# A change to a kernel

A Trainium2 kernel in Tile. Each change is traced through the code before it is run; then its result is given, and at the end why.

## The reference

~~~python
import jax, jax.numpy as jnp
from jax import lax
import numpy as np
D_MODEL = 1024
BATCH = 1
SEQ = 512
DEPTH = 1
N_RET_HEADS = 8
RET_HEAD_DIM = D_MODEL // N_RET_HEADS
RET_WIDTH = N_RET_HEADS * RET_HEAD_DIM
RET_CHUNK = 128
ROPE_BASE = 10000.0
CONV_WIDTH = D_MODEL
CONV_GROUPS = 8
CONV_K = 3
FFN_HIDDEN = -(-8 * D_MODEL // (3 * 256)) * 256
EPS = 1e-6
N_MOD = 6
IN_SPLITS = [RET_WIDTH, RET_WIDTH, RET_WIDTH, RET_WIDTH,
             CONV_WIDTH, CONV_WIDTH, CONV_WIDTH,
             D_MODEL, D_MODEL]
IN_COLS = sum(IN_SPLITS)
kernel_name = "hybrid_retention_shortconv_block"
def rmsnorm(x, g):
    xf = x.astype(jnp.float32)
    y = xf * lax.rsqrt(jnp.mean(xf * xf, axis=-1, keepdims=True) + EPS)
    return (y * g.astype(jnp.float32)).astype(x.dtype)
def head_layernorm(y):
    yf = y.astype(jnp.float32)
    mu = jnp.mean(yf, axis=-1, keepdims=True)
    var = jnp.mean((yf - mu) ** 2, axis=-1, keepdims=True)
    return ((yf - mu) * lax.rsqrt(var + EPS)).astype(y.dtype)
def modulate(h, shift, scale):
    return h * (1.0 + scale[:, None, :]) + shift[:, None, :]
def rope(t, cos, sin):
    t1, t2 = jnp.split(t, 2, axis=-1)
    out = jnp.concatenate([t1 * cos - t2 * sin, t1 * sin + t2 * cos], axis=-1)
    return out.astype(t.dtype)
def retention_chunkwise(q, k, v, log_gamma):
    B, S, H, d = q.shape
    N = S // RET_CHUNK
    def to_chunks(t):
        return t.reshape(B, N, RET_CHUNK, H, t.shape[-1]).transpose(0, 3, 1, 2, 4)
    qc, kc, vc = to_chunks(q), to_chunks(k), to_chunks(v)
    idx = jnp.arange(RET_CHUNK, dtype=jnp.float32)
    rel = idx[:, None] - idx[None, :]
    lg = log_gamma[:, None, None]
    dmask = jnp.where(rel >= 0, jnp.exp(lg * jnp.maximum(rel, 0.0)), 0.0)
    scores = jnp.einsum('bhncd,bhnmd->bhncm', qc, kc) * dmask[None, :, None]
    inner = jnp.einsum('bhncm,bhnme->bhnce', scores, vc)
    zeta = jnp.exp(log_gamma[:, None] * (RET_CHUNK - 1 - idx)[None, :])
    kv = jnp.einsum('bhncd,bhnce->bhnde', kc * zeta[None, :, None, :, None], vc)
    chunk_decay = jnp.exp(log_gamma * RET_CHUNK)[None, :, None, None]
    def step(R, kv_n):
        return R * chunk_decay + kv_n, R
    _, R_prev = lax.scan(step, jnp.zeros_like(kv[:, :, 0]), kv.transpose(2, 0, 1, 3, 4))
    R_prev = R_prev.transpose(1, 2, 0, 3, 4)
    xi = jnp.exp(log_gamma[:, None] * (idx + 1.0)[None, :])
    cross = jnp.einsum('bhncd,bhnde->bhnce', qc, R_prev) * xi[None, :, None, :, None]
    out = inner + cross
    return out.transpose(0, 2, 3, 1, 4).reshape(B, S, H, vc.shape[-1])
def setup_inputs(seed: int = 0) -> dict:
    key = jax.random.key(seed)
    ks = jax.random.split(key, 20)
    D = D_MODEL
    nrm = lambda k, shape, fan_in, s=1.0: s * jax.random.normal(k, shape, jnp.float32) * fan_in ** -0.5
    x = jax.random.normal(ks[0], (BATCH, SEQ, D), jnp.float32)
    c = jax.random.normal(ks[1], (BATCH, D), jnp.float32)
    positions = jnp.broadcast_to(jnp.arange(SEQ, dtype=jnp.int32)[None, :], (BATCH, SEQ))
    return {
        "x": x,
        "c": c,
        "positions": positions,
        "ada_w": nrm(ks[2], (DEPTH, D, N_MOD * D), D, 0.1),
        "ada_b": 0.02 * jax.random.normal(ks[3], (DEPTH, N_MOD * D), jnp.float32),
        "norm_mix_g": 1.0 + 0.02 * jax.random.normal(ks[4], (DEPTH, D), jnp.float32),
        "w_in": nrm(ks[5], (DEPTH, D, IN_COLS), D),
        "conv_w": nrm(ks[6], (DEPTH, CONV_K, CONV_WIDTH), CONV_K),
        "ret_w_out": nrm(ks[7], (DEPTH, RET_WIDTH, D), RET_WIDTH),
        "conv_w_out": nrm(ks[8], (DEPTH, CONV_WIDTH, D), CONV_WIDTH),
        "mix_w_out": nrm(ks[9], (DEPTH, D, D), D),
        "norm_ffn_g": 1.0 + 0.02 * jax.random.normal(ks[10], (DEPTH, D), jnp.float32),
        "ffn_w_gate": nrm(ks[11], (DEPTH, D, FFN_HIDDEN), D),
        "ffn_w_up": nrm(ks[12], (DEPTH, D, FFN_HIDDEN), D),
        "ffn_w_down": nrm(ks[13], (DEPTH, FFN_HIDDEN, D), FFN_HIDDEN),
        "final_norm_g": 1.0 + 0.02 * jax.random.normal(ks[14], (D,), jnp.float32),
    }
def reference(x, c, positions, ada_w, ada_b, norm_mix_g, w_in, conv_w, ret_w_out,
              conv_w_out, mix_w_out, norm_ffn_g, ffn_w_gate, ffn_w_up, ffn_w_down,
              final_norm_g):
    B, S, D = x.shape
    H, d = N_RET_HEADS, RET_HEAD_DIM
    log_gamma = jnp.log(1.0 - 2.0 ** (-5.0 - jnp.arange(H, dtype=jnp.float32)))
    inv_freq = 1.0 / (ROPE_BASE ** (jnp.arange(0, d, 2, dtype=jnp.float32) / d))
    ang = positions.astype(jnp.float32)[..., None] * inv_freq
    cos, sin = jnp.cos(ang)[:, :, None, :], jnp.sin(ang)[:, :, None, :]
    split_pts = list(np.cumsum(IN_SPLITS)[:-1])
    cs = jax.nn.silu(c)
    for l in range(DEPTH):
        mod = cs @ ada_w[l] + ada_b[l]
        sh_m, sc_m, gt_m, sh_f, sc_f, gt_f = jnp.split(mod, N_MOD, axis=-1)
        h = modulate(rmsnorm(x, norm_mix_g[l]), sh_m, sc_m)
        proj = h @ w_in[l]
        q, k, v, g_ret, b_cv, c_cv, u_cv, g_a, g_b = jnp.split(proj, split_pts, axis=-1)
        q = rope(q.reshape(B, S, H, d), cos, sin)
        k = rope(k.reshape(B, S, H, d), cos, sin) * (d ** -0.5)
        v = v.reshape(B, S, H, d)
        y_ret = head_layernorm(retention_chunkwise(q, k, v, log_gamma)).reshape(B, S, RET_WIDTH)
        y_a = (jax.nn.silu(g_ret) * y_ret) @ ret_w_out[l]
        u = c_cv * u_cv
        u_pad = jnp.pad(u, ((0, 0), (CONV_K - 1, 0), (0, 0)))
        w = conv_w[l]
        conv = u_pad[:, 0:S] * w[0]
        for tap in range(1, CONV_K):
            conv = conv + u_pad[:, tap:tap + S] * w[tap]
        y_b = (b_cv * conv) @ conv_w_out[l]
        merged = jax.nn.sigmoid(g_a) * y_a + jax.nn.sigmoid(g_b) * y_b
        x = x + gt_m[:, None, :] * (merged @ mix_w_out[l])
        h = modulate(rmsnorm(x, norm_ffn_g[l]), sh_f, sc_f)
        f = (jax.nn.silu(h @ ffn_w_gate[l]) * (h @ ffn_w_up[l])) @ ffn_w_down[l]
        x = x + gt_f[:, None, :] * f
    return rmsnorm(x, final_norm_g)
_drawn_inputs = setup_inputs
def setup_inputs(seed=0):
    import zlib
    import numpy as np
    out = dict(_drawn_inputs(seed))
    spreads = {}
    factors = {'ada_b': 3.287,
     'norm_mix_g': 8.0,
     'ret_w_out': 2.746,
     'norm_ffn_g': 64.0,
     'final_norm_g': 8.292}
    for name, (base, spread) in spreads.items():
        noise = np.random.default_rng([zlib.crc32(name.encode()), seed]).standard_normal(out[name].shape)
        drawn = base * np.exp(spread * noise) if base else spread * noise
        out[name] = __import__('jax').numpy.asarray(drawn.astype(out[name].dtype))
    for name, factor in factors.items():
        out[name] = (out[name] * factor).astype(out[name].dtype)
    return out
~~~

## The kernel

This version passes the check below.

~~~python
import math
from contextlib import ExitStack
import numpy as np
import concourse.bass as bass
import concourse.tile as tile
from concourse import mybir
from concourse.masks import make_identity
from concourse._compat import with_exitstack
F32 = mybir.dt.float32
F32R = mybir.dt.float32r
BF16 = mybir.dt.bfloat16
I32 = mybir.dt.int32
AF = mybir.ActivationFunctionType
ALU = mybir.AluOpType
AX = mybir.AxisListType
P = 128
S = 512
D = 1024
H = 8
KT = D // P
NT = S // P
FFN = 2816
NF = FFN // P
EPS = 1e-6
TWOPI = 2.0 * math.pi
MAGIC = 1.5 * 2.0**23
HALF = 0.4999999
COL = {n: i * D for i, n in enumerate(("q", "k", "v", "g", "b", "c", "u", "ga", "gb"))}
ADA = {n: i * D for i, n in enumerate(("sh_m", "sc_m", "gt_m", "sh_f", "sc_f", "gt_f"))}
def inv_two_pi_parts():
    from fractions import Fraction
    rest = Fraction("0.15915494309189533576888376337251436203445964574045644874766734405889679763")
    parts = []
    for _ in range(5):
        m, e = math.frexp(float(rest))
        p = math.ldexp(round(m * 4096), e - 12)
        parts.append(p)
        rest -= Fraction(p)
    return parts
class InTurn:
    def __init__(self, tc, engine):
        self.tc, self.engine, self.strict, self.last = tc, engine, False, None
    def __getattr__(self, name):
        op = getattr(self.engine, name)
        def run(*args, **kw):
            if self.strict and self.last is not None:
                with self.tc.issue_after(self.last.ins):
                    self.last = op(*args, **kw)
            else:
                self.last = op(*args, **kw)
            return self.last
        return run
@with_exitstack
def block_kernel(ctx, tc, x, c, positions, ada_w, ada_b, norm_mix_g, w_in, conv_w, ret_w_out,
                 conv_w_out, mix_w_out, norm_ffn_g, ffn_w_gate, ffn_w_up, ffn_w_down,
                 final_norm_g, inv_freq, decay, out):
    nc = tc.nc
    pe, vec, act, pool = (InTurn(tc, e) for e in (nc.tensor, nc.vector, nc.scalar, nc.gpsimd))
    mm, transpose = pe.matmul, pe.transpose
    cp = ctx.enter_context(tc.tile_pool(name="cp", bufs=1))
    hp = ctx.enter_context(tc.tile_pool(name="hp", bufs=1))
    wp = ctx.enter_context(tc.tile_pool(name="wp", bufs=4))
    tp = ctx.enter_context(tc.tile_pool(name="tp", bufs=32))
    sp = ctx.enter_context(tc.tile_pool(name="sp", bufs=4))
    ps = ctx.enter_context(tc.tile_pool(name="ps", bufs=4, space=bass.MemoryType.PSUM))
    def slot(name, dt=F32, shape=None):
        return tp.tile(shape or [P, S], dt, tag="slot", name=name)
    def scr(name, dt=F32, shape=None):
        return tp.tile(shape or [P, S], dt, tag="scr", bufs=12, name=name)
    def misc(name, dt=F32):
        return tp.tile([P, S], dt, tag="misc", bufs=6, name=name)
    def acc(name):
        return ps.tile([P, S], F32, tag="acc", bufs=4, name=name)
    def aux(name, shape=None):
        return ps.tile(shape or [P, S], F32, tag="aux", bufs=2, name=name)
    def pv(name):
        return ps.tile([P, S], F32, tag="pv", bufs=2, name=name)
    def load_raw(src, k0, nk, n0, nn, name):
        t = wp.tile([P, nk, nn], F32, tag="raw", bufs=3, name=name)
        with tc.issue_after(load_raw.last.ins):
            load_raw.last = nc.sync.dma_start(
                t, src[k0 * P:(k0 + nk) * P, n0:n0 + nn].rearrange("(k p) n -> p k n", p=P))
        return t
    def split(view, shape, name, eng=None):
        hi = wp.tile(shape, F32R, tag="hi", name=name + "_h")
        act.copy(hi, view)
        lo = wp.tile(shape, F32R, tag="lo", name=name + "_l")
        (eng or vec).tensor_tensor(lo, view, hi.bitcast(F32), ALU.subtract)
        return hi, lo
    def split_act(src, name, hi=None, lo=None, eng=None):
        hi = slot(name + "_h", F32R) if hi is None else hi
        lo = slot(name + "_l", F32R) if lo is None else lo
        act.copy(hi, src)
        (eng or vec).tensor_tensor(lo, src, hi.bitcast(F32), ALU.subtract)
        return hi, lo
    def mm3(o, wh, wl, xh, xl, first, last):
        mm(o, lhsT=wl, rhs=xh, start=first, stop=False)
        mm(o, lhsT=wh, rhs=xl, start=False, stop=False)
        mm(o, lhsT=wh, rhs=xh, start=False, stop=last)
    small = nc.gpsimd
    rows = cp.tile([P, P], F32, name="rows")
    vec.memset(rows, 0.0)
    R_ADA, R_GM, R_GF, R_CW = 0, 48, 56, 64
    small.dma_start(rows[0:48], ada_b.rearrange("o (r p) -> (o r) p", p=P))
    small.dma_start(rows[48:56], norm_mix_g.rearrange("o (r p) -> (o r) p", p=P))
    small.dma_start(rows[56:64], norm_ffn_g.rearrange("o (r p) -> (o r) p", p=P))
    small.dma_start(rows[64:88], conv_w.rearrange("o t (r p) -> (o t r) p", p=P))
    ident = cp.tile([P, P], F32, name="ident")
    make_identity(nc, ident)
    eps_t = cp.tile([P, 1], F32, name="eps_t")
    nc.gpsimd.memset(eps_t, EPS)
    ones32 = cp.tile([P, P], F32, name="ones32")
    nc.gpsimd.memset(ones32, 1.0)
    blk = cp.tile([P, P], F32, name="blk")
    nc.gpsimd.memset(blk, 0.0)
    nc.gpsimd.memset(blk[0:64, 0:64], 1.0)
    nc.gpsimd.memset(blk[64:128, 64:128], 1.0)
    HS = S // 2
    c_sb = cp.tile([P, KT], F32, name="c_sb")
    nc.sync.dma_start(c_sb, c.rearrange("o (p k) -> (o p) k", p=P))
    small = nc.gpsimd
    ivf = cp.tile([P, 1], F32, name="ivf")
    small.dma_start(ivf, inv_freq.rearrange("(f o) -> f o", o=1))
    posi = cp.tile([P, HS], I32, name="posi")
    for i in range(2):
        small.dma_start(posi[64 * i:64 * i + 64],
                        positions[0, HS * i:HS * (i + 1)].partition_broadcast(64))
    x2 = x[0].rearrange("(t p) (h n) -> t h p n", p=P, n=S)
    cs = cp.tile([P, KT], F32, name="cs")
    act.activation(cs, c_sb, AF.Silu)
    warm = cp.tile([P, 1], F32, name="warm")
    with tc.issue_after(act.last.ins):
        act.activation(warm, eps_t, AF.Sqrt)
    blkr = cp.tile([P, P], F32R, name="blkr")
    act.copy(blkr, blk)
    onesr = cp.tile([P, P], F32R, name="onesr")
    act.copy(onesr, ones32)
    vecs = []
    def rows_by_feature():
        tr = aux("tr_rows")
        transpose(tr[:, 0:P], rows, ident)
        vecs.append(cp.tile([P, P], F32, name="vecs"))
        act.copy(vecs[0], tr[:, 0:P])
    aw = ada_w[0].rearrange("(p k) n -> p k n", p=P)
    aw6 = ada_w[0].rearrange("(p k) (s n) -> p k s n", p=P, n=D)
    def ada_sum(pieces, n, name):
        a = sp.tile([P, n], F32, tag="adaacc", bufs=2, name=f"acc_{name}")
        for k, piece in enumerate(pieces):
            m = n // len(piece)
            for i, w in enumerate(piece):
                o = a[:, i * m:(i + 1) * m]
                if k == 0:
                    vec.tensor_scalar_mul(o, w, cs[:, 0:1])
                else:
                    vec.scalar_tensor_tensor(o, w, cs[:, k:k + 1], o, ALU.mult, ALU.add)
        return a
    mod = {}
    for f in ("m", "f"):
        mod["a_" + f] = cp.tile([P, KT], F32, name="a_" + f)
        mod["s_" + f] = cp.tile([P, KT], F32, name="s_" + f)
    ada_raw = {}
    ADA_PE = (0,)
    def ada_load(f, j, n):
        s0 = 0 if f == "m" else 3
        cols = slice(j * P, (j + n) * P)
        pieces = []
        if f == "m":
            raw = wp.tile([P, KT, 2, P], F32, tag="raw", bufs=3, name=f"ada_{f}{j}")
            for k in range(0, KT, 4):
                for i in range(2):
                    load_raw.last = nc.sync.dma_start(raw[:, k:k + 4, i],
                                                      aw6[:, k:k + 4, s0 + i, cols])
            pieces = [[raw[:, k].rearrange("p s n -> p (s n)")] for k in range(KT)]
        else:
            for k in range(0, KT, 4):
                raw = wp.tile([P, 4, 2, n * P], F32, tag="raw", bufs=3, name=f"ada_{f}{j}_{k}")
                for i in range(2):
                    load_raw.last = nc.sync.dma_start(raw[:, :, i], aw6[:, k:k + 4, s0 + i, cols])
                pieces += [[raw[:, q].rearrange("p s n -> p (s n)")] for q in range(4)]
        ada_raw[f, j] = pieces
    def mod_vecs(f, j, n):
        pieces = ada_raw.pop((f, j))
        pt = aux(f"mod_{f}{j}")
        if f == "m" and j in ADA_PE:
            for i in range(2):
                for k in range(KT):
                    mm(pt[:, i:i + 1], lhsT=pieces[k][0][:, i * P:(i + 1) * P], rhs=cs[:, k:k + 1],
                       start=k == 0, stop=k == KT - 1)
        else:
            a = ada_sum(pieces, 2 * n * P, f"{f}{j}")
            for i in range(2 * n):
                mm(pt[:, i:i + 1], lhsT=a[:, i * P:(i + 1) * P], rhs=ones32[:, 0:1],
                   start=True, stop=True)
        if not vecs:
            rows_by_feature()
        r0 = R_ADA + ADA["sc_" + f] // P + j
        r1 = R_ADA + ADA["sh_" + f] // P + j
        g0 = (R_GM if f == "m" else R_GF) + j
        av = mod["a_" + f][:, j:j + n]
        vec.tensor_tensor(av, pt[:, n:2 * n], vecs[0][:, r0:r0 + n], ALU.add)
        vec.scalar_tensor_tensor(av, av, 1.0, vecs[0][:, g0:g0 + n], ALU.add, ALU.mult)
        vec.tensor_tensor(mod["s_" + f][:, j:j + n], pt[:, 0:n], vecs[0][:, r1:r1 + n], ALU.add)
    def half_ss(part, s, h, name):
        junk = sp.tile([P, S], BF16, tag="junk", bufs=2, name=f"{name}_j{h}")
        act.activation(junk, part, AF.Square, accum_out=s[:, h:h + 1])
    def row_rstd(s, name):
        r = sp.tile([P, 1], F32, tag="rr", name=name + "_r")
        vec.tensor_tensor(r, s[:, 0:1], s[:, 1:2], ALU.add)
        act.activation(r, r, AF.Sqrt, scale=1.0 / D, bias=eps_t)
        vec.reciprocal(r, r)
        return r
    ang, angh, ah = misc("ang"), misc("angh", F32R), misc("ah")
    fr, fy, ft = misc("fr"), misc("fy"), misc("ft")
    ivp = inv_two_pi_parts()
    def to_frac(o, a, scale, n):
        pool.tensor_scalar(fy[:, 0:n], a, scale, MAGIC, ALU.mult, ALU.add)
        yield pool.tensor_scalar(fy[:, 0:n], fy[:, 0:n], 1.0, -MAGIC, ALU.mult, ALU.add)
        if scale != 1.0:
            pool.tensor_scalar(o, a, scale, 0.0, ALU.mult, ALU.add)
            a = o
        yield pool.tensor_tensor(o, a, fy[:, 0:n], ALU.subtract)
    def add_scaled(o, a, scale):
        pool.tensor_scalar(fy[:, 0:HS], a, scale, 0.0, ALU.mult, ALU.add)
        yield pool.tensor_tensor(o, o, fy[:, 0:HS], ALU.add)
    def rotary():
        pool.tensor_copy(ang[:, 0:HS], posi)
        yield pool.tensor_scalar(ang[:, 0:HS], ang[:, 0:HS], ivf, None, ALU.mult)
        act.copy(angh[:, 0:HS], ang[:, 0:HS])
        yield pool.tensor_copy(ah[:, 0:HS], angh[:, 0:HS].bitcast(F32))
        yield pool.tensor_tensor(ah[:, HS:S], ang[:, 0:HS], ah[:, 0:HS], ALU.subtract)
        f = fr[:, 0:HS]
        yield from to_frac(fr, ah, ivp[0], S)
        yield from to_frac(fr, fr, 1.0, S)
        yield from to_frac(ft, ah, ivp[1], S)
        yield pool.tensor_tensor(fr, fr, ft, ALU.add)
        yield from to_frac(ft[:, 0:HS], ah[:, 0:HS], ivp[2], HS)
        yield pool.tensor_tensor(f, f, ft[:, 0:HS], ALU.add)
        yield pool.tensor_tensor(f, f, fr[:, HS:S], ALU.add)
        yield from add_scaled(f, ah[:, HS:S], ivp[2])
        yield from add_scaled(f, ah[:, 0:HS], ivp[3])
        yield from add_scaled(f, ah[:, HS:S], ivp[3])
        yield from add_scaled(f, ah[:, 0:HS], ivp[4])
        yield from to_frac(f, f, 1.0, HS)
        yield pool.tensor_scalar(fr[:, HS:S], f, 1.0, 0.25, ALU.mult, ALU.add)
        yield from to_frac(fr[:, HS:S], fr[:, HS:S], 1.0, HS)
    rotary_steps = rotary()
    def rotary_on(n):
        for _ in range(n):
            if next(rotary_steps, None) is None:
                return
    wi = w_in[0]
    xs = [[None] * 2 for _ in range(NT)]
    w_raw = {}
    def x_load():
        for t in range(NT):
            xt = wp.tile([P, 2, S], F32, tag="hi", name=f"x_{t}")
            for h in range(2):
                xs[t][h] = xt[:, h]
                nc.sync.dma_start(xs[t][h], x2[t, h])
    def w_load(k):
        for n in "vkq":
            w_raw[n, k] = scr(f"w_{n}0_{k}", F32, [P, 2, 2 * P])
            load_raw.last = nc.sync.dma_start(
                w_raw[n, k], wi[k * P:(k + 2) * P, COL[n]:COL[n] + 2 * P].rearrange(
                    "(k p) n -> p k n", p=P))
    loads = [lambda: ada_load("m", 0, 1), x_load, lambda: w_load(0)]
    for k in range(1, KT):
        loads.append(lambda k=k: ada_load("m", k, 1))
        if k % 2 == 0:
            loads.append(lambda k=k: w_load(k))
    plan = [4, 6, 7, 9, 10, 12, 13, 13]
    pe.strict = pool.strict = True
    for fn in loads[:2]:
        fn()
    made = [2]
    ssq = sp.tile([P, NT, 2], F32, tag="ssq", bufs=1, name="ssq")
    r4 = sp.tile([P, NT], F32, tag="r4", bufs=1, name="r4")
    act.strict = vec.strict = True
    def x_squares(t):
        half_ss(xs[t][0], ssq[:, t], 0, f"n1_{t}")
        junk = sp.tile([P, S], BF16, tag="junk2", bufs=1, name=f"n1k_{t}")
        vec.scalar_tensor_tensor(junk, xs[t][1], 1.0, xs[t][1], ALU.mult, ALU.mult,
                                 accum_out=ssq[:, t, 1:2])
        vec.tensor_tensor(r4[:, t:t + 1], ssq[:, t, 0:1], ssq[:, t, 1:2], ALU.add)
    def x_sqrt(t):
        r = r4[:, t:t + 1]
        act.activation(r, r, AF.Sqrt, scale=1.0 / D, bias=eps_t)
    def x_scaled(t):
        r = r4[:, t:t + 1]
        vec.reciprocal(r, r)
        vec.tensor_scalar_mul(xs[t][0], xs[t][0], r)
    x_squares(0)
    x_squares(1)
    x_sqrt(0)
    x_scaled(0)
    x_squares(2)
    x_sqrt(1)
    x_scaled(1)
    x_squares(3)
    x_sqrt(2)
    x_sqrt(3)
    x_scaled(2)
    mod_vecs("m", 0, 1)
    x_scaled(3)
    rotary_on(1)
    Hh = hp.tile([P, KT, S], F32R, tag="Hh", name="Hh")
    Hl = hp.tile([P, KT, S], F32R, tag="Hl", name="Hl")
    grp = [("v", 0), ("v", 1), ("k", 0), ("k", 1), ("q", 0), ("q", 1)]
    gps = {}
    for i, g in enumerate(grp):
        gps[g] = acc(f"p_{g[0]}{g[1]}") if i < 4 else pv(f"p_{g[0]}{g[1]}")
    wt = {}
    hist = []
    PRE = (12, 4, 4, 4, 4, 4, 4, 4)
    W_POOL = [("q", 0)] + [(n, k) for k in (2, 4, 6) for n in "vkq"][:-2]
    ROT = (2, 3, 3, 3, 6, 7, 9)
    hlast = []
    def w_split(n, k):
        wt[n, k] = split_act(w_raw.pop((n, k)), "", slot(f"w_{n}0_{k}_h", F32R, [P, 2, 2 * P]),
                             slot(f"w_{n}0_{k}_l", F32R, [P, 2, 2 * P]),
                             pool if (n, k) in W_POOL else None)
    def ready(k):
        for fn in loads[made[0]:plan[k]]:
            fn()
        made[0] = max(made[0], plan[k])
        if k:
            mod_vecs("m", k, 1)
        if k == 0:
            for n in "vkq":
                w_split(n, k)
        tx = aux(f"tx_{k}")
        for t in range(NT):
            transpose(tx[:, t * P:(t + 1) * P],
                                xs[t][k // 4][:, (k % 4) * P:(k % 4 + 1) * P], ident)
        h32 = slot(f"h32_{k}")
        av, sv = mod["a_m"][:, k:k + 1], mod["s_m"][:, k:k + 1]
        act.activation(h32, tx, AF.Identity, scale=av, bias=sv)
        hist.append(act.copy(Hh[:, k, :], h32))
        hlast.append(vec.tensor_tensor(Hl[:, k, :], h32, Hh[:, k, :].bitcast(F32), ALU.subtract))
        if k % 2 and k + 1 < KT:
            for n in "vkq":
                w_split(n, k + 1)
    def products(k):
        ops = []
        for part in range(3):
            at = k == 0 and part == 0, k == KT - 1 and part == 2
            x = (Hl if part == 2 else Hh)[:, k, :]
            for n, i in grp:
                w = wt[n, k - k % 2][1 if part == 0 else 0][:, k % 2, :]
                if n == "v":
                    for t in range(2):
                        ts = slice((2 * i + t) * P, (2 * i + t + 1) * P)
                        ops.append((n, i, gps[n, i][:, 2 * t * P:2 * (t + 1) * P], x[:, ts], w,
                                    (at[0] and t == 0, at[1] and t == 1)))
                else:
                    ops.append((n, i, gps[n, i], w[:, i * P:(i + 1) * P], x, at))
        if k == KT - 1:
            ops.sort(key=lambda o: grp.index(o[:2]))
        return ops
    ready(0)
    act.strict = vec.strict = False
    with tc.issue_after(act.last.ins):
        rotary_on(2)
        for t in range(NT):
            act.mul(xs[t][1], xs[t][1], r4[:, t:t + 1])
    for k in range(KT):
        for i, (_, _, o, w, x, (first, last)) in enumerate(products(k)):
            if i == PRE[k] and k + 1 < KT:
                ready(k + 1)
                rotary_on(ROT[k])
            mm(o, lhsT=w, rhs=x, start=first, stop=last)
    rotary_on(100)
    pe.strict = pool.strict = False
    gate_w = {}
    def gate_split(p, i):
        if i == 0:
            gate_w[p] = load_raw(wi, 0, KT, COL["g"] + 2 * p * P, 2 * P, f"w_g{p}").rearrange(
                "p k (h e c) -> p k h e c", h=2, e=2)
        hi, lo = split(gate_w[p][:, :, :, i, :], [P, KT, 2, 64], f"w_g{p}{i}")
        gate_w[p, i] = [w.rearrange("p k h c -> p k (h c)") for w in (hi, lo)]
    with tc.issue_after(hist[-1].ins), tc.issue_after(hlast[-1].ins):
        for i in range(2):
            gate_split(0, i)
    with tc.issue_after(vec.last.ins):
        vec.tensor_scalar(fr, fr, HALF, -HALF, ALU.min, ALU.max)
    hist.append(act.last)
    later = []
    def after(n, fn):
        later.append([n, fn])
    def tick():
        due = [e for e in later if e[0] <= 1]
        later[:] = [[n - 1, fn] for n, fn in later if n > 1]
        for _, fn in due:
            fn()
    ropeC = cp.tile([P, S], F32, name="ropeC")
    ropeS = cp.tile([P, S], F32, name="ropeS")
    def rope_tables():
        for half in range(2):
            a0 = slice(half * 64, half * 64 + 64)
            for dup in range(2):
                o0 = slice(dup * 64, dup * 64 + 64)
                t0 = slice(half * HS, half * HS + HS)
                with tc.issue_after(hist[-1].ins):
                    act.activation(ropeC[o0, t0], fr[a0, HS:S], AF.Sin, scale=TWOPI)
                    act.activation(ropeS[o0, t0], fr[a0, 0:HS], AF.Sin,
                                   scale=TWOPI if dup == 0 else -TWOPI)
    def rope(pt, name):
        a = scr(name + "_a")
        b = scr(name + "_b")
        vec.tensor_tensor(a, pt, ropeC, ALU.mult)
        vec.tensor_tensor(b[0:64], pt[64:128], ropeS[64:128], ALU.mult)
        vec.tensor_tensor(b[64:128], pt[0:64], ropeS[0:64], ALU.mult)
        vec.tensor_tensor(a, a, b, ALU.add)
        return split_act(a, name)
    def value(pt, name, into, b):
        pt = pt.rearrange("p (q n) -> p q n", n=P)
        mean = sp.tile([P, NT], F32, tag="vm", name=name + "_m")
        vec.tensor_reduce(mean, pt, axis=AX.X, op=ALU.add)
        vec.tensor_scalar_mul(mean, mean, 1.0 / P)
        vc = scr(name + "_c", F32, [P, NT, P])
        vec.tensor_tensor(vc, pt, mean.unsqueeze(2).to_broadcast([P, NT, P]), ALU.subtract)
        into[b] = split_act(vc, name, slot(name + "_h", F32R, [P, NT, P]),
                            slot(name + "_l", F32R, [P, NT, P]))
    def value_proj(p, eng=None):
        raw = load_raw(wi, 0, KT, COL["v"] + 2 * p * P, 2 * P, f"w_v{p}")
        ws = [split(raw[:, 4 * s:4 * s + 4, :], [P, 4, 2 * P], f"w_v{p}{s}", eng) for s in range(2)]
        for b in range(2):
            pt = acc(f"p_v{p}{b}")
            for k in range(KT):
                wh, wl = (w[:, k % 4, :] for w in ws[k // 4])
                for t in range(2):
                    ts = slice((2 * b + t) * P, (2 * b + t + 1) * P)
                    o = pt[:, 2 * t * P:2 * (t + 1) * P]
                    mm(o, lhsT=Hl[:, k, ts], rhs=wh, start=k == 0 and t == 0, stop=False)
                    mm(o, lhsT=Hh[:, k, ts], rhs=wl, start=False, stop=False)
                    mm(o, lhsT=Hh[:, k, ts], rhs=wh, start=False, stop=k == KT - 1 and t == 1)
            yield b, pt
            tick()
    def fm_gemm(pt, wh, wl, Ah, Al, ts=slice(0, S)):
        for k in range(KT):
            xh, xl = (Ah[:, k, ts], Al[:, k, ts]) if Al is not None else Ah[k]
            kh, kl = (wh[k], wl[k]) if isinstance(wh, list) else (wh[:, k, :], wl[:, k, :])
            mm3(pt[:, ts], kh, kl, xh, xl, k == 0, k == KT - 1)
        return pt
    def proj(src, col, Ah, Al, name, eng=None):
        raw = load_raw(src, 0, KT, col, 2 * P, "w_" + name)
        for i in range(2):
            wh, wl = split(raw[:, :, i * P:(i + 1) * P], [P, KT, P], f"w_{name}{i}", eng)
            yield i, fm_gemm(acc(f"p_{name}{i}"), wh, wl, Ah, Al)
            tick()
    def gate_proj(p):
        for i in range(2):
            if p:
                gate_split(p, i)
            wh, wl = gate_w.pop((p, i))
            yield i, fm_gemm(acc(f"p_g{p}{i}"), wh, wl, Hh, Hl)
            tick()
    ret_in = [None] * H
    def retention(p, kk, qq, vv, gg):
        dec, ys, sm = {}, {}, {}
        yh = [scr(f"y{p}_{e}") for e in range(2)]
        sqs = {}
        def scores(u):
            i, j = divmod(u, NT)
            n = S - j * P
            if j == 0:
                dec[i] = misc(f"dec{2 * p + i}")
                with tc.issue_after(load_raw.last.ins):
                    nc.sync.dma_start(dec[i], decay[2 * p + i])
            st = aux(f"st{p}_{u}")
            mm3(st[:, 0:n], kk[i][0][:, j * P:(j + 1) * P], kk[i][1][:, j * P:(j + 1) * P],
                qq[i][0][:, j * P:], qq[i][1][:, j * P:], True, True)
            s32 = scr(f"sm{p}_{u}")
            vec.tensor_tensor(s32[:, 0:n], st[:, 0:n], dec[i][:, 0:n], ALU.mult)
            sh, sl = scr(f"sh{p}_{u}", F32R), scr(f"sl{p}_{u}", F32R)
            sm[u] = split_act(s32[:, 0:n], "", sh[:, 0:n], sl[:, 0:n])
        def values(u):
            i, j = divmod(u, NT)
            if j == 0:
                ys[i] = pv(f"y{p}{i}")
            vh, vl = (v[:, 2 * (j % 2) + i, :] for v in vv[j // 2])
            mm3(ys[i][:, j * P:], vh, vl, sm[u][0], sm[u][1], j == 0, j == NT - 1)
            if j == NT - 1:
                for e in range(2):
                    act.copy(yh[e][64 * i:64 * i + 64], ys[i][64 * e:64 * e + 64])
        def squares():
            sq = [scr(f"sq{p}{e}") for e in range(2)]
            for e in range(2):
                act.activation(sq[e], yh[e], AF.Square)
            vec.tensor_tensor(sq[0], sq[0], sq[1], ALU.add)
            sqs[0] = split_act(sq[0], "", scr(f"sq{p}_h", F32R), scr(f"sq{p}_l", F32R))
        rstd = [None]
        def variance():
            var = aux(f"var{p}")
            mm(var, lhsT=blkr, rhs=sqs[0][1], start=True, stop=False)
            mm(var, lhsT=blkr, rhs=sqs[0][0], start=False, stop=True)
            rstd[0] = scr(f"rstd{p}")
            act.activation(rstd[0], var, AF.Sqrt, scale=1.0 / P, bias=eps_t)
            vec.reciprocal(rstd[0], rstd[0])
            for e in range(2):
                yn = scr(f"yn{p}{e}")
                vec.tensor_tensor(yn, yh[e], gg[e], ALU.mult)
                vec.tensor_tensor(yn, yn, rstd[0], ALU.mult)
                ret_in[2 * p + e] = split_act(yn, f"ri{2 * p + e}")
        def step(u):
            if u < 8:
                scores(u)
            if u >= 1:
                values(u - 1)
        for u in range(9):
            after(2 + u, lambda u=u: step(u))
        after(11, squares)
        after(12, variance)
    for p in range(H // 2):
        kk, qq, vv, gg = {}, {}, {}, {}
        if p == 0:
            for i in range(2):
                value(gps["v", i], f"v{p}{i}", vv, i)
            rope_tables()
            for i in range(2):
                kk[i] = rope(gps["k", i], f"k{p}{i}")
            for i in range(2):
                qq[i] = rope(gps["q", i], f"q{p}{i}")
        else:
            for i, pt in value_proj(p, pool if p == 1 else None):
                value(pt, f"v{p}{i}", vv, i)
            for i, pt in proj(wi, COL["k"] + 2 * p * P, Hh, Hl, f"k{p}"):
                kk[i] = rope(pt, f"k{p}{i}")
            for i, pt in proj(wi, COL["q"] + 2 * p * P, Hh, Hl, f"q{p}"):
                qq[i] = rope(pt, f"q{p}{i}")
        retention(p, kk, qq, vv, gg)
        for i, pt in gate_proj(p):
            gg[i] = slot(f"g{p}{i}")
            act.activation(gg[i], pt, AF.Silu)
    conv_in = [None] * KT
    for p in range(KT // 2):
        cc, uu = {}, {}
        for i, pt in proj(wi, COL["c"] + 2 * p * P, Hh, Hl, f"c{p}"):
            cc[i] = scr(f"c{p}{i}")
            act.copy(cc[i], pt)
        for i, pt in proj(wi, COL["u"] + 2 * p * P, Hh, Hl, f"u{p}"):
            u = cc[i]
            vec.tensor_tensor(u, pt, cc[i], ALU.mult)
            f = 2 * p + i
            cw = [vecs[0][:, R_CW + 8 * t + f:R_CW + 8 * t + f + 1] for t in range(3)]
            cv = scr(f"cv{f}")
            vec.tensor_scalar_mul(cv, u, cw[2])
            vec.scalar_tensor_tensor(cv[:, 1:S], u[:, 0:S - 1], cw[1], cv[:, 1:S], ALU.mult,
                                     ALU.add)
            vec.scalar_tensor_tensor(cv[:, 2:S], u[:, 0:S - 2], cw[0], cv[:, 2:S], ALU.mult,
                                     ALU.add)
            uu[i] = cv
        for i, pt in proj(wi, COL["b"] + 2 * p * P, Hh, Hl, f"b{p}"):
            vec.tensor_tensor(uu[i], pt, uu[i], ALU.mult)
            conv_in[2 * p + i] = split_act(uu[i], f"ci{2 * p + i}")
    def ret_out(p):
        raw = wp.tile([P, KT, 2 * P], F32, tag="raw", bufs=3, name=f"w_ya{p}")
        src = ret_w_out[0, :, 2 * p * P:2 * (p + 1) * P].rearrange(
            "(q h e c) n -> h e c q n", h=2, e=2, c=64)
        dst = raw.rearrange("p (q e) n -> p e q n", e=2)
        for h in range(2):
            for e in range(2):
                load_raw.last = nc.sync.dma_start(dst[64 * h:64 * h + 64, e], src[h, e])
        for i in range(2):
            wh, wl = split(raw[:, :, i * P:(i + 1) * P], [P, KT, P], f"w_ya{p}{i}")
            yield i, fm_gemm(acc(f"p_ya{p}{i}"), wh, wl, ret_in, None)
            tick()
    m_a = [None] * KT
    merged = [None] * KT
    for p in range(KT // 2):
        sg = {}
        for i, pt in proj(wi, COL["ga"] + 2 * p * P, Hh, Hl, f"ga{p}"):
            sg[i] = scr(f"sga{p}{i}")
            act.activation(sg[i], pt, AF.Sigmoid)
        for i, pt in ret_out(p):
            vec.tensor_tensor(sg[i], pt, sg[i], ALU.mult)
            m_a[2 * p + i] = sg[i]
        ada_load("f", 2 * p, 2)
        mod_vecs("f", 2 * p, 2)
    gate = {}
    def gate_vec(name):
        gate[name] = [misc(f"{name}_{h}") for h in range(2)]
        for h in range(2):
            with tc.issue_after(load_raw.last.ins):
                nc.sync.dma_start(
                    gate[name][h],
                    ada_b[0, ADA[name] + h * S:ADA[name] + (h + 1) * S].partition_broadcast(P))
        for j in range(4):
            raw = wp.tile([P, KT, 2 * P], F32, tag="raw", bufs=3, name=f"ada_{name}{j}")
            col = ADA[name] + 2 * j * P
            load_raw.last = nc.sync.dma_start(raw, aw[:, :, col:col + 2 * P])
            a = ada_sum([[raw[:, k]] for k in range(KT)], 2 * P, f"{name}{j}")
            gh = sp.tile([P, 2 * P], F32R, tag="gh", bufs=1, name=f"gh_{name}{j}")
            gl = sp.tile([P, 2 * P], F32R, tag="gl", bufs=1, name=f"gl_{name}{j}")
            act.copy(gh, a)
            vec.tensor_tensor(gl, a, gh.bitcast(F32), ALU.subtract)
            pt = aux(f"gp_{name}{j}")
            mm(pt[:, 0:2 * P], lhsT=onesr, rhs=gl, start=True, stop=False)
            mm(pt[:, 0:2 * P], lhsT=onesr, rhs=gh, start=False, stop=True)
            gv = gate[name][j // 2][:, (j % 2) * 2 * P:(j % 2 + 1) * 2 * P]
            vec.tensor_tensor(gv, gv, pt[:, 0:2 * P], ALU.add)
    for p in range(KT // 2):
        sg = {}
        for i, pt in proj(wi, COL["gb"] + 2 * p * P, Hh, Hl, f"gb{p}"):
            sg[i] = scr(f"sgb{p}{i}")
            act.activation(sg[i], pt, AF.Sigmoid)
        for i, pt in proj(conv_w_out[0], 2 * p * P, conv_in, None, f"yb{p}"):
            f = 2 * p + i
            vec.tensor_tensor(sg[i], pt, sg[i], ALU.mult)
            vec.tensor_tensor(sg[i], sg[i], m_a[f], ALU.add)
            merged[f] = split_act(sg[i], f"mg{f}")
        if p == 1:
            gate_vec("gt_m")
    def tm_gemm(src, acts, k0, nk, h, groups, early, name):
        ws = []
        for kc in range(0, nk, 4):
            m = min(4, nk - kc)
            raw = load_raw(src, k0 + kc, m, h * S, S, f"w_{name}{h}_{kc}")
            for s in range(0, m, 2):
                ws.append(split(raw[:, s:s + 2, :], [P, 2, S], f"w_{name}{h}_{kc + s}"))
        def one(k, t):
            wh, wl = ws[k // 2][0][:, k % 2, :], ws[k // 2][1][:, k % 2, :]
            ah, al = acts[k]
            ts = slice(t * P, (t + 1) * P)
            mm(groups[t], lhsT=al[:, ts], rhs=wh, start=k == 0, stop=False)
            mm(groups[t], lhsT=ah[:, ts], rhs=wl, start=False, stop=False)
            mm(groups[t], lhsT=ah[:, ts], rhs=wh, start=False, stop=k == nk - 1)
        for k in range(early):
            for t in range(NT):
                one(k, t)
        for t in range(NT):
            for k in range(early, nk):
                one(k, t)
            yield t
    x1 = [[slot(f"x1_{t}_{h}") for h in range(2)] for t in range(NT)]
    with tc.issue_after(load_raw.last.ins):
        for t in range(NT):
            for h in range(2):
                nc.sync.dma_start(x1[t][h], x2[t, h])
    def add_gated(t, h, pt, g):
        d = scr(f"dx_{g}{t}{h}")
        vec.tensor_tensor(d, pt, gate[g][h], ALU.mult)
        vec.tensor_tensor(x1[t][h], x1[t][h], d, ALU.add)
    Gh = hp.tile([P, KT, S], F32R, tag="Hh", name="Gh")
    Gl = hp.tile([P, KT, S], F32R, tag="Hl", name="Gl")
    ss2 = [sp.tile([P, 2], F32, tag="ss", name=f"n2s_{t}") for t in range(NT)]
    def norm2(t):
        r = row_rstd(ss2[t], f"n2_{t}")
        xn = []
        for h in range(2):
            xn.append(scr(f"xn2_{t}{h}"))
            vec.tensor_scalar_mul(xn[h], x1[t][h], r)
        def rest():
            ts = slice(t * P, (t + 1) * P)
            for h in range(2):
                tx = aux(f"tx2_{t}{h}", [P, 4, P])
                for k in range(4):
                    nc.tensor.transpose(tx[:, k, :], xn[h][:, k * P:(k + 1) * P], ident)
                ks = slice(4 * h, 4 * h + 4)
                h32 = scr(f"h232_{t}{h}", F32, [P, 4, P])
                for k in range(4):
                    q = slice(4 * h + k, 4 * h + k + 1)
                    if k % 2:
                        act.activation(h32[:, k, :], tx[:, k, :], AF.Identity,
                                       scale=mod["a_f"][:, q], bias=mod["s_f"][:, q])
                    else:
                        vec.tensor_scalar(h32[:, k, :], tx[:, k, :], mod["a_f"][:, q],
                                          mod["s_f"][:, q], ALU.mult, ALU.add)
                act.copy(Gh[:, ks, ts], h32)
                vec.tensor_tensor(Gl[:, ks, ts], h32, Gh[:, ks, ts].bitcast(F32), ALU.subtract)
        after(1, rest)
    early_w = []
    raw = load_raw(ffn_w_gate[0], 0, KT, 0, 2 * P, "w_fg0")
    for i in range(2):
        wh, wl = [], []
        for k in range(0, KT, 4):
            h, l = split_act(raw[:, k:k + 4, i * P:(i + 1) * P], "",
                             slot(f"w_fg0{i}_{k}h", F32R, [P, 4, P]),
                             slot(f"w_fg0{i}_{k}l", F32R, [P, 4, P]))
            wh += [h[:, q, :] for q in range(4)]
            wl += [l[:, q, :] for q in range(4)]
        early_w.append((wh, wl))
    for h in range(2):
        groups = [acc(f"mix{h}_{t}") for t in range(NT)]
        for t in tm_gemm(mix_w_out[0], merged, 0, KT, h, groups, 4 if h == 0 else 0, "mix"):
            tick()
            add_gated(t, h, groups[t], "gt_m")
            half_ss(x1[t][h], ss2[t], h, f"n2_{t}")
            if h == 1:
                norm2(t)
    def first_ffn():
        ws, pts = list(early_w), [acc(f"p_fg0{i}") for i in range(2)]
        raw = load_raw(ffn_w_up[0], 0, KT, 0, 2 * P, "w_fu0")
        for i in range(2):
            ws.append(split(raw[:, :, i * P:(i + 1) * P], [P, KT, P], f"w_fu0{i}", pool))
            pts.append(acc(f"p_fu0{i}"))
        for half in range(2):
            for i in range(4):
                fm_gemm(pts[i], ws[i][0], ws[i][1], Gh, Gl, slice(half * HS, half * HS + HS))
                if half == 0 and i == 0:
                    tick()
                if half == 1 and i >= 2:
                    yield i - 2, pts[i - 2], pts[i]
    def swiglu(col):
        if col == 0:
            for i, pg, pu in first_ffn():
                g = scr(f"fg{col}_{i}")
                act.activation(g, pg, AF.Silu)
                vec.tensor_tensor(g, pu, g, ALU.mult)
                yield split_act(g, f"fa{i}")
            return
        gg = {}
        for i, pt in proj(ffn_w_gate[0], col, Gh, Gl, f"fg{col}"):
            gg[i] = scr(f"fg{col}_{i}")
            act.activation(gg[i], pt, AF.Silu)
        for i, pt in proj(ffn_w_up[0], col, Gh, Gl, f"fu{col}"):
            vec.tensor_tensor(gg[i], pt, gg[i], ALU.mult)
            yield split_act(gg[i], f"fa{col}_{i}")
    o2 = out[0].rearrange("(t p) (h n) -> t h p n", p=P, n=S)
    ss3 = [sp.tile([P, 2], F32, tag="ss", name=f"nfs_{t}") for t in range(NT)]
    PARTS = ((0, 12), (12, 10))
    for part, (f0, nf) in enumerate(PARTS):
        af = []
        for q in range(nf // 2):
            af += swiglu((f0 + 2 * q) * P)
        if part == 0:
            gate_vec("gt_f")
        for h in range(2):
            groups = [acc(f"dn{part}{h}_{t}") for t in range(NT)]
            if part == 1 and h == 0:
                fg = [misc(f"fg_{i}") for i in range(2)]
                for i in range(2):
                    with tc.issue_after(load_raw.last.ins):
                        nc.sync.dma_start(
                            fg[i], final_norm_g[i * S:(i + 1) * S].partition_broadcast(P))
            for t in tm_gemm(ffn_w_down[0], af, f0, nf, h, groups, nf - (6 if part and h else 4),
                             f"dn{part}"):
                add_gated(t, h, groups[t], "gt_f")
                if part == 1:
                    half_ss(x1[t][h], ss3[t], h, f"nf_{t}")
                    vec.tensor_tensor(x1[t][h], x1[t][h], fg[h], ALU.mult)
                if part == 1 and h == 1:
                    r = row_rstd(ss3[t], f"nf_{t}")
                    for i in range(2):
                        o = scr(f"o_{t}{i}")
                        if i:
                            vec.tensor_scalar_mul(o, x1[t][i], r)
                        else:
                            act.mul(o, x1[t][i], r)
                        nc.sync.dma_start(o2[t, i], o)
_INS = ["x", "c", "positions", "ada_w", "ada_b", "norm_mix_g", "w_in", "conv_w", "ret_w_out",
        "conv_w_out", "mix_w_out", "norm_ffn_g", "ffn_w_gate", "ffn_w_up", "ffn_w_down",
        "final_norm_g"]
def shape_constants():
    e = np.arange(0, P, 2, dtype=np.float32) / np.float32(P)
    inv_freq = np.float32(1) / np.power(10000.0, e.astype(np.float64)).astype(np.float32)
    lg = np.log(1.0 - 2.0 ** (-5.0 - np.arange(H))).astype(np.float32).astype(np.float64)
    rel = np.arange(S)[None, :] - np.arange(P)[:, None]
    dec = np.exp(lg[:, None, None] * np.maximum(rel, 0)[None]) * (rel >= 0)[None] * P**-0.5
    return np.tile(inv_freq, 2), dec.astype(np.float32)
def kernel(**inputs):
    import concourse.bacc as bacc
    from concourse.bass_utils import run_bass_kernel_spmd
    nc = bacc.Bacc("TRN2", target_bir_lowering=False, num_devices=1)
    arrays, args = {}, []
    given = {n: np.ascontiguousarray(inputs[n]) for n in _INS}
    given["inv_freq"], given["decay"] = shape_constants()
    for name, a in given.items():
        arrays[f"in_{name}_dram"] = a
        args.append(nc.dram_tensor(f"in_{name}_dram", a.shape, mybir.dt.from_np(a.dtype),
                                   kind="ExternalInput").ap())
    args.append(nc.dram_tensor("out_0_dram", (1, S, D), F32, kind="ExternalOutput").ap())
    with tile.TileContext(nc) as tc:
        block_kernel(tc, *args)
    r = run_bass_kernel_spmd(nc, [arrays], core_ids=[0])
    return r.results[0]["out_0_dram"]
~~~

## The check

Each version is built for the chip and then run in the instruction-level simulator with its race detector on. The run must end, and the outputs must be finite and agree with the reference within bounds. A version can fail by a data race, a semaphore race, a deadlock, NaN or inf, wrong values, a read of memory that it has not written, or a refusal by the build. The simulator fills memory that was never written with NaN and refuses most reads of bytes that still belong to an earlier tile. Tile gives a tile its slot at its first write; tiles of one tag take their slots in the order in which the code first writes them, while other ready work may be reordered; a deadlock over slots is found when the kernel is built. The race detector takes semaphore waits and drains, with what follows from them, as order. Queue order serves between TensorE's matmuls and transposes, except in the row-tile case below; on another engine it does not order a compute instruction's write after an earlier compute instruction's read, whatever the distance. It also counts as data races, when nothing orders them, two engines on one PSUM bank and 32-partition quadrant, reads included; two matmuls from different row tiles of one tiling mode into one bank and quadrant; and two Pool instructions in which different Q7 cores both read or both write the same 16 partitions, the cores being counted from each operand's start partition. A wait on an engine's compute instruction covers its earlier compute instructions. Most reads of SBUF or PSUM bytes last written under another tensor's name are refused, padding included.

## Change 1, to the kernel above

~~~diff
--- before.py
+++ after.py
@@ -202,7 +202,7 @@
         vec.tensor_tensor(mod["s_" + f][:, j:j + n], pt[:, 0:n], vecs[0][:, r1:r1 + n], ALU.add)
     def half_ss(part, s, h, name):
         junk = sp.tile([P, S], BF16, tag="junk", bufs=2, name=f"{name}_j{h}")
-        act.activation(junk, part, AF.Square, accum_out=s[:, h:h + 1])
+        act.activation(junk[:, 0:part.shape[-1]], part, AF.Square, accum_out=s[:, h:h + 1])
     def row_rstd(s, name):
         r = sp.tile([P, 1], F32, tag="rr", name=name + "_r")
         vec.tensor_tensor(r, s[:, 0:1], s[:, 1:2], ALU.add)
@@ -456,6 +456,7 @@
             yield i, fm_gemm(acc(f"p_g{p}{i}"), wh, wl, Hh, Hl)
             tick()
     ret_in = [None] * H
+    RC = 1
     def retention(p, kk, qq, vv, gg):
         dec, ys, sm = {}, {}, {}
         yh = [scr(f"y{p}_{e}") for e in range(2)]
@@ -496,7 +497,9 @@
             mm(var, lhsT=blkr, rhs=sqs[0][0], start=False, stop=True)
             rstd[0] = scr(f"rstd{p}")
             act.activation(rstd[0], var, AF.Sqrt, scale=1.0 / P, bias=eps_t)
-            vec.reciprocal(rstd[0], rstd[0])
+            for i in range(RC):
+                q = rstd[0][:, i * (S // RC):(i + 1) * (S // RC)]
+                vec.reciprocal(q, q)
             for e in range(2):
                 yn = scr(f"yn{p}{e}")
                 vec.tensor_tensor(yn, yh[e], gg[e], ALU.mult)
@@ -611,36 +614,41 @@
             merged[f] = split_act(sg[i], f"mg{f}")
         if p == 1:
             gate_vec("gt_m")
-    def tm_gemm(src, acts, k0, nk, h, groups, early, name):
+    def tm_gemm(src, acts, k0, nk, h, groups, early, name, cut=False):
         ws = []
         for kc in range(0, nk, 4):
             m = min(4, nk - kc)
             raw = load_raw(src, k0 + kc, m, h * S, S, f"w_{name}{h}_{kc}")
             for s in range(0, m, 2):
                 ws.append(split(raw[:, s:s + 2, :], [P, 2, S], f"w_{name}{h}_{kc + s}"))
-        def one(k, t):
-            wh, wl = ws[k // 2][0][:, k % 2, :], ws[k // 2][1][:, k % 2, :]
+        parts = [(t, slice(0, S)) for t in range(NT)]
+        if cut:
+            parts[-1:] = [(NT - 1, slice(i * HS, (i + 1) * HS)) for i in range(2)]
+        def one(k, i):
+            t, cs = parts[i]
+            wh, wl = ws[k // 2][0][:, k % 2, cs], ws[k // 2][1][:, k % 2, cs]
             ah, al = acts[k]
             ts = slice(t * P, (t + 1) * P)
-            mm(groups[t], lhsT=al[:, ts], rhs=wh, start=k == 0, stop=False)
-            mm(groups[t], lhsT=ah[:, ts], rhs=wl, start=False, stop=False)
-            mm(groups[t], lhsT=ah[:, ts], rhs=wh, start=False, stop=k == nk - 1)
+            o = groups[i][:, cs]
+            mm(o, lhsT=al[:, ts], rhs=wh, start=k == 0, stop=False)
+            mm(o, lhsT=ah[:, ts], rhs=wl, start=False, stop=False)
+            mm(o, lhsT=ah[:, ts], rhs=wh, start=False, stop=k == nk - 1)
         for k in range(early):
-            for t in range(NT):
-                one(k, t)
-        for t in range(NT):
+            for i in range(len(parts)):
+                one(k, i)
+        for i, part in enumerate(parts):
             for k in range(early, nk):
-                one(k, t)
-            yield t
+                one(k, i)
+            yield part if cut else part[0]
     x1 = [[slot(f"x1_{t}_{h}") for h in range(2)] for t in range(NT)]
     with tc.issue_after(load_raw.last.ins):
         for t in range(NT):
             for h in range(2):
                 nc.sync.dma_start(x1[t][h], x2[t, h])
-    def add_gated(t, h, pt, g):
-        d = scr(f"dx_{g}{t}{h}")
-        vec.tensor_tensor(d, pt, gate[g][h], ALU.mult)
-        vec.tensor_tensor(x1[t][h], x1[t][h], d, ALU.add)
+    def add_gated(t, h, pt, g, cs=slice(0, S)):
+        d = scr(f"dx_{g}{t}{h}_{cs.start}")[:, cs]
+        vec.tensor_tensor(d, pt[:, cs], gate[g][h][:, cs], ALU.mult)
+        vec.tensor_tensor(x1[t][h][:, cs], x1[t][h][:, cs], d, ALU.add)
     Gh = hp.tile([P, KT, S], F32R, tag="Hh", name="Gh")
     Gl = hp.tile([P, KT, S], F32R, tag="Hl", name="Gl")
     ss2 = [sp.tile([P, 2], F32, tag="ss", name=f"n2s_{t}") for t in range(NT)]
@@ -717,7 +725,7 @@
             vec.tensor_tensor(gg[i], pt, gg[i], ALU.mult)
             yield split_act(gg[i], f"fa{col}_{i}")
     o2 = out[0].rearrange("(t p) (h n) -> t h p n", p=P, n=S)
-    ss3 = [sp.tile([P, 2], F32, tag="ss", name=f"nfs_{t}") for t in range(NT)]
+    ss3 = [sp.tile([P, 3], F32, tag="ss3", name=f"nfs_{t}") for t in range(NT)]
     PARTS = ((0, 12), (12, 10))
     for part, (f0, nf) in enumerate(PARTS):
         af = []
@@ -733,21 +741,33 @@
                     with tc.issue_after(load_raw.last.ins):
                         nc.sync.dma_start(
                             fg[i], final_norm_g[i * S:(i + 1) * S].partition_broadcast(P))
-            for t in tm_gemm(ffn_w_down[0], af, f0, nf, h, groups, nf - (6 if part and h else 4),
-                             f"dn{part}"):
-                add_gated(t, h, groups[t], "gt_f")
-                if part == 1:
-                    half_ss(x1[t][h], ss3[t], h, f"nf_{t}")
-                    vec.tensor_tensor(x1[t][h], x1[t][h], fg[h], ALU.mult)
-                if part == 1 and h == 1:
-                    r = row_rstd(ss3[t], f"nf_{t}")
-                    for i in range(2):
-                        o = scr(f"o_{t}{i}")
-                        if i:
-                            vec.tensor_scalar_mul(o, x1[t][i], r)
-                        else:
-                            act.mul(o, x1[t][i], r)
-                        nc.sync.dma_start(o2[t, i], o)
+            if part == 0 or h == 0:
+                for t in tm_gemm(ffn_w_down[0], af, f0, nf, h, groups, nf - 4, f"dn{part}"):
+                    add_gated(t, h, groups[t], "gt_f")
+                    if part == 1:
+                        half_ss(x1[t][h], ss3[t], h, f"nf_{t}")
+                        vec.tensor_tensor(x1[t][h], x1[t][h], fg[h], ALU.mult)
+                continue
+            groups.append(aux("dn_last"))
+            xg = {}
+            for t, cs in tm_gemm(ffn_w_down[0], af, f0, nf, h, groups, nf - 6, f"dn{part}", True):
+                add_gated(t, h, groups[NT if cs.start else t], "gt_f", cs)
+                half_ss(x1[t][h][:, cs], ss3[t], 1 + cs.start // HS, f"nf_{t}")
+                if cs.start == 0:
+                    xg[t] = scr(f"xg_{t}")
+                else:
+                    vec.tensor_tensor(ss3[t][:, 1:2], ss3[t][:, 0:1], ss3[t][:, 1:2], ALU.add)
+                vec.tensor_tensor(xg[t][:, cs], x1[t][h][:, cs], fg[h][:, cs], ALU.mult)
+                if cs.stop < S:
+                    continue
+                r = row_rstd(ss3[t][:, cs.start // HS:], f"nf_{t}")
+                for i in (1, 0):
+                    o = scr(f"o_{t}{i}")
+                    if i:
+                        vec.tensor_scalar_mul(o, xg[t], r)
+                    else:
+                        act.mul(o, x1[t][0], r)
+                    nc.sync.dma_start(o2[t, i], o)
 _INS = ["x", "c", "positions", "ada_w", "ada_b", "norm_mix_g", "w_in", "conv_w", "ret_w_out",
         "conv_w_out", "mix_w_out", "norm_ffn_g", "ffn_w_gate", "ffn_w_up", "ffn_w_down",
         "final_norm_g"]
~~~

### Trace

1. Hunks in order.
 - `half_ss`: the activation output becomes `junk[:, 0:part.shape[-1]]`.
 - `RC = 1`; the reciprocal of `rstd[0]` becomes a loop over `RC` column pieces.
 - `tm_gemm`: gains `cut`, a `parts` list, column slices on weights and PSUM, and a different yield.
 - `add_gated`: gains a column slice `cs`, and the scr name carries `cs.start`.
 - `ss3`: `[P, 3]` under a new tag `ss3` in `sp` (4 bufs).
 - Tail: part 0 and part 1 half 0 keep the old loop; part 1 half 1 adds `aux("dn_last")`, `xg` tiles (tag scr), three partial sums, and output order (1, 0).

2. `half_ss`. In `x_squares`, `xs[t][0]` is `xt[:, h]` of `[P, 2, S]`, so the last size is 512 and the slice is the whole junk tile. For `x1[t][h]` it is 512 again. For a half it is 256, so input and output shapes match. Junk is never read, so its stale half is harmless.

3. `RC`: `range(1)` gives `q = rstd[0][:, 0:512]`. This is the same instruction as before, and `q` is local to `variance`.

4. `tm_gemm` without `cut`. `parts` is `[(0, 0:512), ..., (3, 0:512)]`, `groups[i]` is `groups[t]`, and `yield part[0]` gives t. The mix loop and down loops receive integers as before. Early counts: part 0 is 12-4=8 and part 1 half 0 is 10-4=6, equal to the old expression.

5. `tm_gemm` with `cut`. `parts[-1:] = [(NT - 1, slice(i * HS, ...))...]` yields five entries: t=0,1,2 full, (3, 0:256), (3, 256:512).
 For k=0, i=0: `o = groups[0][:, 0:512]`, first matmul start=True. For i=3: `groups[3][:, 0:256]`, `ts` 384:512, weights `[:, 0, 0:256]`. For i=4: `groups[4][:, 256:512]`, the same `ts`, weights 256:512.
 Last trip k=9, i=4: `ws[4]`, stop=True. Does `groups` have five entries? `groups.append(aux("dn_last"))` runs before the generator starts, giving index 4 = NT.

6. Could the two halves destroy each other's accumulation? The Trainium skill says that a `first_mm` matmul clears the written bits of the whole 2 KiB bank over its quadrants. The halves would clash in one bank, but `groups[3]` is an acc tile and `groups[4]` an aux tile. PSUM is padded to a bank, so acc 4 + aux 2 + pv 2 = 8 banks, and each half has its own. It also means that VectorE reading half one does not share a bank with TensorE writing half two. Every group opens at k=0 once.

7. Are unwritten PSUM columns read? `groups[NT if cs.start else t]` picks `groups[3]` for start 0 and `groups[4]` for 256; `add_gated` reads `pt[:, cs]`, exactly the written columns. The scr tile `d` is written and read over the same `cs`. Clean.

8. Weight slots. Tags `hi` and `lo` have 4 bufs, while nk=10 needs 5 splits. The fifth waits for `ws[0]`, used at k=0,1. Early is 10-6=4, so k=0..3 run for all five parts before any later k; `ws[0]` and `ws[1]` are finished without needing `ws[4]`. The remaining `ws[2]`, `ws[3]`, `ws[4]` fit in 4. No cycle arises there.
 Aux: the earlier aux users (`gp_gt_f*`, `tx2`) have their readers in earlier code, so `dn_last` gets a bank without depending on its own loop.

9. A name clash: `for t, cs in tm_gemm(...)` rebinds `cs` in `block_kernel`, the very variable that `ada_sum` and `mod_vecs` read as the silu tile. Who calls them afterwards? `gate_vec("gt_f")` runs at `part == 0`, and the `mod_vecs` calls earlier still; the rebinding loop is the last of the program. Inside `tm_gemm`, `t, cs = parts[i]` is local to `one`, and `add_gated` has a parameter. The rebinding therefore reaches no later reader.

10. Sums, t=0..2: column 0 is written in half 0 by `half_ss(x1[t][h], ss3[t], h, ...)`, column 1 by index 1 + 0//256 = 1. `row_rstd(ss3[t][:, 0:])` adds columns 0 and 1. Column 2 is unwritten but unread.
 t=3, first half: column 1 written, `xg[3][:, 0:256]` written, then `continue` since 256 < 512. Second half: index 1 + 256//256 = 2; then `ss3[:, 1:2]` becomes columns 0+1; `row_rstd(ss3[t][:, 1:])` adds that and column 2. The total covers all 1024 columns, each once. The column-1 read by VectorE after ScalarE's write is a tracked dependency of Tile.

11. Values. At half 0 the square is taken before `x1 *= fg[0]`, so `x1[t][0]` is already scaled by the gain. At half 1 `half_ss` reads the unscaled `x1[t][1]`, and `xg` receives `x1 * fg[1]`. Output 1 is `xg * r`, output 0 is `x1[t][0] * r`; each goes to `o2[t, i]`. For t=3 both `xg` halves are written before `vec.tensor_scalar_mul(o, xg[t], r)`. The result equals the reference's final norm.

12. Slots of tag scr (12). First-write order per t is d, xg, o1, o0; for t=3 it is d, xg, d, o1, o0. Only `xg[3]` spans two trips, and d dies at its add, so nothing waits on a later tile. `ss3` has 4 tiles for 4 bufs and no longer waits on `ss`.

13. SBUF bytes per partition, with small tiles at 32: cp 8992, hp 32768, wp 24576+32768=57344, tp 65536+24576+12288=102400, sp 9664; sum 211168. The new tag adds 4×32=128, giving 211296 against about 208 KiB. It fits.

14. Operands: VectorE has at most one PSUM input (`pt[:, cs]`), all SBUF pairs start at partition 0, and a 256-column matmul stays within a bank. `act.mul` with a `[P, 1]` r is an existing form.

15. Weighing: no fault was met. The riskiest new access is the split fourth group, whose two start matmuls would spoil each other in one bank; `groups.append(aux("dn_last"))` closes it. The rebinding of `cs` comes next and is closed by being last. The forecast is a pass, with leftover risk in slot scheduling.

Verdict before the run: it passes the check (chance of passing: 92 in 100).

### Result

The version passed the check.

## Why change 1 passed

A near version gave wrong values:

~~~text
output 0 (1, 512, 1024): relative error 2.139e-01 (under 2e-2 is asked for); farthest at (0, 389, 396): 96.96394348144531 for 62.92458724975586
~~~

From that version to this one:

~~~diff
--- before.py
+++ after.py
@@ -457,4 +457,5 @@
             tick()
     ret_in = [None] * H
+    RC = 1
     def retention(p, kk, qq, vv, gg):
         dec, ys, sm = {}, {}, {}
@@ -497,5 +498,7 @@
             rstd[0] = scr(f"rstd{p}")
             act.activation(rstd[0], var, AF.Sqrt, scale=1.0 / P, bias=eps_t)
-            vec.reciprocal(rstd[0], rstd[0])
+            for i in range(RC):
+                q = rstd[0][:, i * (S // RC):(i + 1) * (S // RC)]
+                vec.reciprocal(q, q)
             for e in range(2):
                 yn = scr(f"yn{p}{e}")
@@ -754,5 +757,5 @@
                     xg[t] = scr(f"xg_{t}")
                 else:
-                    vec.tensor_tensor(ss3[t][:, 0:1], ss3[t][:, 0:1], ss3[t][:, 1:2], ALU.add)
+                    vec.tensor_tensor(ss3[t][:, 1:2], ss3[t][:, 0:1], ss3[t][:, 1:2], ALU.add)
                 vec.tensor_tensor(xg[t][:, cs], x1[t][h][:, cs], fg[h][:, cs], ALU.mult)
                 if cs.stop < S:
~~~

The place most easily broken is the row sum of squares for the split last tile, t=3. Three partial sums go to columns 0, 1 and 2 of `ss3[3]`: half 0 of the features, then columns 0:256 and 256:512 of half 1. `row_rstd` adds only two adjacent columns, and for t=3 it is called on `ss3[t][:, cs.start // HS:]`, that is columns 1 and 2. The fold must therefore land in column 1, and `vec.tensor_tensor(ss3[t][:, 1:2], ss3[t][:, 0:1], ss3[t][:, 1:2], ALU.add)` puts it there.

The near version wrote the fold to `ss3[t][:, 0:1]`, which `row_rstd` then never read. Half 0's 512 features dropped out of the mean, so the sum was about half and the scale about 1.41 times too large, with some spread from row to row. The message fits: row 389 lies in tile 3 (384 to 511), and 96.96/62.92 is about 1.54. A quarter of the rows off by about 0.41 gives about 0.21 overall, near the reported 2.139e-01.

The rule comes from the code: the fold's destination must lie inside the slice passed to `row_rstd`. The `RC` loop with `RC = 1` issues the same single reciprocal and plays no part.

On a chip. No chip run of this version is shown, and a pass in the simulator leaves that open.

The trace in hindsight. Step 10 decided it: it followed the fold into column 1 and `row_rstd` over columns 1 and 2, "The total covers all 1024 columns, each once", which is exactly where the near version failed. Step 6 closed the other real risk, the two starts in one bank, by the separate aux tile. Step 13's total of 211296 is only partly itemised, and the result shows that the build found space. Step 12's slot count and step 8's weight slots are likewise settled by the built program. The final step ranked the bank split as riskiest; the fold was at least as exposed.

To carry over. When a reduction is split into more partial sums but the combining helper still adds a fixed number of columns, check that the fold's destination lies inside the slice the helper is given, for the split tile and for the unsplit ones.
